# A change to a kernel

A Trainium2 kernel in Tile. Each change is traced through the code before it is run; then its result is given, and at the end why.

## The inputs

From the reference program:

~~~python
D_MODEL = 1024
BATCH = 1
SEQ = 256
DEPTH = 2
HEAD_DIM = 64
A_Q_HEADS = 8
A_KV_HEADS = 2
A_GROUP = A_Q_HEADS // A_KV_HEADS
A_WINDOW = 128
A_BLOCK = 128
B_HEADS = 8
GRID_W = 64
NA_KH = 8
NA_KW = 16
RET_HEADS = 8
RET_DK = D_MODEL // RET_HEADS
RET_DV = 2 * D_MODEL // RET_HEADS
RET_CHUNK = 128
D_FF = 4 * D_MODEL
N_EVEN = (DEPTH + 1) // 2
N_ODD = DEPTH // 2
EVEN_SPLITS = (A_Q_HEADS * HEAD_DIM, A_KV_HEADS * HEAD_DIM, A_KV_HEADS * HEAD_DIM,
               B_HEADS * HEAD_DIM, B_HEADS * HEAD_DIM, B_HEADS * HEAD_DIM)
EVEN_IN = sum(EVEN_SPLITS)
EVEN_MIX = (A_Q_HEADS + B_HEADS) * HEAD_DIM
ODD_SPLITS = (RET_HEADS * RET_DK, RET_HEADS * RET_DK, RET_HEADS * RET_DV, RET_HEADS * RET_DV)
ODD_IN = sum(ODD_SPLITS)
ODD_MIX = RET_HEADS * RET_DV
RMS_EPS = 1e-6
GN_EPS = 1e-5
DEPTH_2 = 1
MOBA_HEADS = 8
MOBA_BLOCK = 256
MOBA_TOPK = 3
MOBA_Q_CHUNK = 8
DSA_HEADS = 8
DSA_TOPK = 256
DSA_Q_CHUNK = 16
IDX_HEADS = 8
IDX_DIM = 64
MEM_LEN = 256
X_HEADS = 4
def setup_inputs(seed=0):
    out = dict(first_inputs(seed))
    for name, value in second_inputs(seed + 1).items():
        if name != "x":
            out[name + "_2"] = value
    return out
def setup_inputs(seed=0):
    import zlib
    import numpy as np
    out = dict(_drawn_inputs(seed))
    spreads = {}
    factors = {'attn_norm_e': 5.679,
     'q_norm_a': 8.0,
     'k_norm_a': 8.0,
     'sink_a': 8.0,
     'q_norm_b': 8.0,
     'k_norm_b': 8.0,
     'rpb_b': 8.0,
     'ret_norm_o': 3.434,
     'ret_gn_o': 7.131,
     'mem_2': 3.498,
     'g_in_2': 8.0,
     'b_merge_2': 8.0,
     'g_mem_2': 8.0,
     'w_mem_kv_2': 3.345,
     'w_up_cross_2': 3.334}
    for name, (base, spread) in spreads.items():
        noise = np.random.default_rng([zlib.crc32(name.encode()), seed]).standard_normal(out[name].shape)
        drawn = base * np.exp(spread * noise) if base else spread * noise
        out[name] = __import__('jax').numpy.asarray(drawn.astype(out[name].dtype))
    for name, factor in factors.items():
        out[name] = (out[name] * factor).astype(out[name].dtype)
    return out
~~~

## The kernel

This version passes the check below. Parts that the changes do not touch are left out, as marked.

~~~python
from contextlib import ExitStack
import numpy as np
import concourse.bass as bass
import concourse.tile as tile
from concourse import mybir
F32 = mybir.dt.float32
F32R = mybir.dt.float32r
AF = mybir.ActivationFunctionType
ALU = mybir.AluOpType
AX = mybir.AxisListType
PSUM = bass.MemoryType.PSUM
P = 128
S = 256
D = 1024
NT = 2
RMS_EPS = 1e-6
GN_EPS = 1e-5
NEG = -1e30
PAD = 32
G_ATTN, G_MLP0, G_MLP1, G_RET, G_GN, G_IN, G_MEM = 0, 8, 16, 24, 32, 48, 56
# ... lines 21 to 28 stand in the diff
def halfway(pool, n, dt, **kw):
    return pool.tile([P, n + 32], dt, **kw)[:, 16:16 + n]
class Pools:
    def __init__(self, tc, ctx, name):
        self.lines = ctx.enter_context(tc.tile_pool(name=name, bufs=1))
        self.mid = ctx.enter_context(tc.tile_pool(name=name + "_h", bufs=1))
        self.rest = ctx.enter_context(tc.tile_pool(name=name + "_s", bufs=1))
    def tile(self, shape, dt, **kw):
        n = 4
        for d in shape[1:]:
            n *= d
        return (self.rest if n % 512 else self.lines).tile(shape, dt, **kw)
    def half(self, n, dt, **kw):
        return halfway(self.mid, n, dt, **kw)
class Task:
    def __init__(self, gen, seq, prio, cond):
        self.gen, self.seq, self.prio, self.cond = gen, seq, prio, cond
class Kernel:
    RAW, WB, LOOK = 4, 5, 3
# ... lines 48 to 55 stand in the diff
        self.smallp = ctx.enter_context(tc.tile_pool(name="small", bufs=1))
        self.smallp.tile([P, PAD], F32, name="pad")
        self.mainp = ctx.enter_context(tc.tile_pool(name="main", bufs=1))
        self.wp = ctx.enter_context(tc.tile_pool(name="wp", bufs=1))
        self.ps = ctx.enter_context(tc.tile_pool(name="ps", bufs=1, space=PSUM))
        self.now = 0.0
        self.free = {"T": 0.0, "A": 0.0, "V": 0.0, "P": 0.0, "D": 0.0}
        self.ready, self.used, self.touch = {}, {}, {}
        self.tasks, self.seq, self.cur = [], 0, None
        self.res = {}
        self.banks = [0.0] * 8
        self.ev = {}
        self.mpool = None
    def spawn(self, gen, delay=0.0, prio=1):
        self.seq += 1
        self.tasks.append(Task(gen, self.seq, prio, ("at", self.now + delay)))
    def fire(self, *keys, at=0.0):
        for k in keys:
            self.ev[k] = at
    def give(self, name, n=1):
        self.res[name] += n
# ... lines 77 to 99 left out
        self.cur = task
# ... lines 101 to 105 left out
        task.cond = y if isinstance(y, tuple) else ("at", self.now + y)
    def drive(self, gen):
        self.spawn(gen, prio=self.FILL)
        while self.tasks:
            ready, later = [], []
            for task in self.tasks:
# ... lines 112 to 117 left out
                prio = task.prio() if callable(task.prio) else task.prio
# ... lines 119 to 126 left out
    def _cols(ap):
        lo = hi = ap.offset % ap.ap[0][0]
        for step, n in ap.ap[1:]:
            lo, hi = lo + min(0, step * (n - 1)), hi + max(0, step * (n - 1))
        return ap.tensor.name, lo, hi
    def _mark(self, table, ap, t, eng):
        name, lo, hi = self._cols(ap)
        table[name] = [w for w in table.get(name, ()) if w[0] < lo or w[1] > hi] + [(lo, hi, t, eng)]
    def _last(self, table, ap, eng):
        name, lo, hi = self._cols(ap)
        t = 0.0
        for a, b, end, e in table.get(name, ()):
            if a <= hi and lo <= b:
                if e == eng:
                    lat = 0.0 if eng == "T" else 0.12
                else:
                    lat = self.LAT if eng == "T" else 0.2 if e == "T" else 0.13
                t = max(t, end + lat)
        return t
# ... lines 146 to 175 left out
    def act(self, out, in_, func, bias=None, scale=1.0, accum_out=None):
        kw = {}
        ins, outs = [in_], [out]
        if bias is not None:
            kw["bias"] = bias
            ins.append(bias)
        if accum_out is not None:
            kw["accum_out"] = accum_out
            outs.append(accum_out)
        if not isinstance(scale, float):
            ins.append(scale)
        cost = self._n(out) / 1200 + 0.093 * (len(ins) + len(outs) - 1) - (0.042 if in_.space == PSUM else 0.0)
        end = yield from self._op("A", cost, outs, ins)
        self.nc.scalar.activation(out, in_, func, scale=scale, **kw)
        return end
    def vtt(self, out, a, b, op):
        end = yield from self._op("V", self._n(out) / 960 + 0.07, [out], [a, b])
        self.nc.vector.tensor_tensor(out, a, b, op=op)
        return end
    def vts(self, out, a, s1, s2, op0, op1=None):
        ptr = [s for s in (s1, s2) if s is not None and not isinstance(s, float)]
        fast = 2 if out.space == a.space else 1
        end = yield from self._op("V", self._n(out) / (960 * fast) + 0.07 + 0.06 * len(ptr), [out], [a] + ptr)
        if op1 is None:
            self.nc.vector.tensor_scalar(out, a, s1, s2, op0)
        else:
            self.nc.vector.tensor_scalar(out, a, s1, s2, op0, op1)
        return end
    def vstt(self, out, a, s, b, op0, op1):
        ptr = [] if isinstance(s, float) else [s]
        end = yield from self._op("V", self._n(out) / 960 + 0.07 + 0.06 * len(ptr), [out], [a, b] + ptr)
        self.nc.vector.scalar_tensor_tensor(out, a, s, b, op0, op1)
        return end
    def vttr(self, out, a, b, scale, init, op0, op1, acc):
        ptr = [] if isinstance(init, float) else [init]
        end = yield from self._op("V", self._n(out) / 960 + 0.08 + 0.06 * len(ptr), [out, acc], [a, b] + ptr)
# ... lines 212 to 214 left out
        end = yield from self._op("V", self._n(out) / 960 + 0.07, [out], [a])
# ... lines 216 to 218 left out
        end = yield from self._op("V", self._n(a) / 960 + 0.07, [out], [a])
# ... lines 220 to 222 left out
        end = yield from self._op("V", self._n(out) * 0.0064 + 0.07, [out], [a])
        self.nc.vector.reciprocal(out, a)
        return end
    def ptt(self, out, a, b, op):
        end = yield from self._op("P", self._n(out) * 0.0021 + 0.1, [out], [a, b])
        self.nc.gpsimd.tensor_tensor(out, a, b, op=op)
        return end
    def rsqrt(self, out, in_, n):
        end = yield from self._op("P", 0.1 + 0.23 + 0.165 * n, [out], [in_])
        self.nc.gpsimd.tensor_tensor(out, in_, self.mhalf[:, :n], op=ALU.pow)
        return end
    def pdma(self, out, in_):
        self.nc.gpsimd.dma_start(out, in_)
        self.free["P"] = max(self.free["P"], self.now) + 1.04
    def mt(self, shape, name, dt=F32, bufs=1):
        n = 4
        for d in shape[1:]:
            n *= d
        pool = self.smallp if n % 2048 else self.mainp
        return pool.tile(shape, dt, name=name, tag=name, bufs=bufs)
    def bank(self):
        return self.ps.tile([P, 512], F32, name="bank", tag="bank", bufs=8)
# ... lines 245 to 249 left out
        self.touch[out.tensor.name] = (self.free["T"], "T")
    def mm(self, out, lhsT, rhs, start, stop, shared=False):
        self.nc.tensor.matmul(out, lhsT, rhs, start=start, stop=stop, skip_group_check=shared)
        n = out.shape[-1]
        self._pe((n if rhs.dtype == F32R else 4 * max(n, P)) / 2400.0 + self.MMC, out)
    def mm3(self, out, xh, xl, wh, wl, start, stop):
        self.mm(out, xh, wh, start, False)
        self.mm(out, xh, wl, False, False)
        self.mm(out, xl, wh, False, stop)
    def transpose(self, out, in_):
        self.nc.tensor.transpose(out, in_, self.ident)
        self._pe(0.107, out)
    def split(self, hi, lo, src, scale=None):
# ... lines 263 to 265 left out
        yield from self.act(hi, src, AF.Copy, scale=scale)
# ... lines 267 to 269 left out
        add = lambda name, n, w=512: seq.extend([(name, w)] * n)
# ... lines 271 to 304 left out
    def load(self, eng, out, in_):
        eng.dma_start(out, in_)
        n = out.shape[0] * self._n(out) * 4
        self.free["D"] += max(n / 360e3, 0.18)
        self._mark(self.ready, out, self.free["D"] + 1.7, "D")
    def w_dma(self, a=None, b=4):
        i = self.wdma
        if i >= len(self.wseq):
            return
        name, w = self.wseq[i]
        n = 4 * w
        src = self.aps[name][self.woff[i]:self.woff[i] + P * n].rearrange("(p f) -> p f", p=P)
        if i not in self.wraw:
            self.wraw[i] = self.wp.tile([P, 2048], F32, name="raw", tag="raw", bufs=self.RAW)
        raw = self.wraw[i]
        if i < 2:
            for k in range(a or 0, b):
                self.load(self.nc.sync, raw[:, k * w:(k + 1) * w], src[:, k * w:(k + 1) * w])
        else:
            self.nc.sync.dma_start(raw[:, :n], src)
            t0 = max(self.free["D"], self.rawfree[i - self.RAW] if i >= self.RAW else 0.0)
            self.free["D"] = t0 + P * n * 4 / 360e3
            self._mark(self.ready, raw, self.free["D"] + 2.2, "D")
        if b == 4:
            self.wdma += 1
# ... lines 330 to 339 left out
    def w_hi(self):
        for n in range(2 * len(self.wseq)):
# ... lines 342 to 346 left out
            raw = self.wraw[n // 2][:, (n % 2) * m:(n % 2 + 1) * m]
            hi = self.w_tile("hi", n)
# ... lines 349 to 352 left out
    def w_lo(self):
        for n in range(2 * len(self.wseq)):
# ... lines 355 to 357 left out
            raw = self.wraw[n // 2][:, (n % 2) * m:(n % 2 + 1) * m]
            hi = self.whi[n]
            lo = self.w_tile("lo", n)
# ... lines 361 to 368 left out
            if n % 2 == 1:
                del self.wraw[n // 2]
                self.rawfree.append(t)
                self.w_dma()
    def w_get(self, h, j, lo=True):
        if h > self.hcur:
            self.hcur, self.hstart = h, max(self.now, self.free["T"])
        yield ("ev", ("w", h, j) if lo else ("hi", h, min(j, len(self.w_parts(h)) - 1)))
        w = self.wseq[h // 2][1]
        js = slice(j * w, (j + 1) * w)
        parts = [v[:, js] for v in (self.whalf[h] if lo else (self.whi[h],))]
        yield ("op", "T", [], parts)
        return parts if lo else parts[0]
    def w_done(self, h):
        while len(self.wfree) <= h:
            del self.whalf[len(self.wfree)], self.whi[len(self.wfree)]
            self.wfree.append(self.free["T"])
    def panel(self, xT, key, task, tmajor=False):
        xh, xl = xT
        yield ("acq", "bank", 2, 1)
        out = [self.bank(), self.bank()]
        h0 = self.wcur
        self.wcur += 4
        w = self.wseq[h0 // 2][1]
# ... lines 393 to 418 stand in the diff
        out = [self.bank(), self.bank()]
        h0 = self.wcur
        self.wcur += 4
        for k0, n in ((0, 2), (2, 2), (4, 4)):
            for f in range(4):
                o = out[f // 2][:, f % 2 * S:(f % 2 + 1) * S]
                fs = slice(f * P, (f + 1) * P)
                for k in range(k0, k0 + n):
                    yield ("ev", (key, 0, k // 4), (key, 1, k // 4))
                    h = h0 + k // 2
                    wh, wl = yield from self.w_get(h, k % 2)
                    self.mm(o, wh[:, fs], xh[:, k, :], k == 0 and f % 2 == 0, False, True)
                    self.mm(o, wh[:, fs], xl[:, k, :], False, False, True)
                    self.mm(o, wl[:, fs], xh[:, k, :], False, k == 7, True)
                    if f == 3 and k % 2 == 1:
                        self.w_done(h)
                    if k == 7 and f % 2 == 1:
                        self.spawn(task(f // 2, out[f // 2]))
    def proj(self, xT, k0, nk, acc, first, last, key, task=None, cmajor=False):
        xh, xl = xT
        for kg in range(0, nk, 4):
            h0 = self.wcur
            self.wcur += 4
            order = [(c, t) for c in range(2) for t in range(NT)]
            end = last and kg + 4 == nk
            if end and not cmajor:
                order = [(c, t) for t in range(NT) for c in range(2)]
            for c, t in order:
                for j in range(4):
                    k = k0 + kg + j
                    yield ("ev", (key, t, k // 4))
                    h = h0 + c * 2 + j // 2
                    wh, wl = yield from self.w_get(h, j % 2)
                    tk = slice(t * P, (t + 1) * P)
                    kx = k % xh.shape[1]
                    self.mm3(acc[t][c], xh[:, kx, tk], xl[:, kx, tk], wh, wl, first and kg + j == 0,
                             last and kg + j == nk - 1)
                    if t == 1 and j % 2 == 1:
                        self.w_done(h)
                    if end and j == 3:
                        self.spawn(task(t, c, acc[t][c]))
    def boundary(self, scale, key, gcol, xT, st):
        def task(t, c, acc):
            if scale is not None:
                yield ("ev", ("r2", t))
            xs = self.x[t][:, c * 512:(c + 1) * 512]
            if scale is None:
                yield from self.vtt(xs, acc, xs, ALU.add)
            else:
                yield from self.vstt(xs, acc, scale[t], xs, ALU.mult, ALU.add)
# ... lines 469 to 475 stand in the diff
        yield ("acq", "nraw", 1)
        yield ("rdy", x[:, c * 512:(c + 1) * 512])
        yield ("acq", "bank", 1)
        ps = self.bank()
        yield ("op", "T", [], [x[:, c * 512:(c + 1) * 512]])
        for j in range(4):
            k = c * 4 + j
# ... lines 483 to 505 stand in the diff
            ms = self.mt([P, 1], f"ms{t}", bufs=2)
            yield from self.vts(ms, ss[t][:, 0:1], ss[t][:, 1:2], 1.0 / D, ALU.add, ALU.mult)
            yield from self.vts(ms, ms, RMS_EPS, None, ALU.add)
            yield from post(t, ms)
        return [ss[0], ss[1], [], [], fin]
    def xT_tiles(self):
        return [self.mt([P, 8, S], n, F32R) for n in ("xh", "xl")]
    def heads_T(self, src, dst, t, key, scale=1.0):
        n = src.shape[1] // P
        yield ("rdy", src)
        yield ("acq", "bank", 1)
        ps = self.bank()
        yield ("op", "T", [], [src])
        for i in range(n):
            self.transpose(ps[:, i * P:(i + 1) * P], src[:, i * P:(i + 1) * P])
        pv = ps[:, :n * P].rearrange("p (i q) -> p i q", i=n)
        end = yield from self.act(dst[:, :n, t * P:(t + 1) * P], pv, AF.Copy, scale=scale)
        self.done(ps)
        self.fire(key, at=end)
    def split_T(self, src, hi, lo, k0, t, key, scale=None):
        n = src.shape[1] // P
        yield ("rdy", src)
        yield ("acq", "bank", 1)
        ps = self.bank()
# ... lines 530 to 534 left out
        else:
            pv = ps[:, :n * P].rearrange("p (i q) -> p i q", i=n)
            hi, lo = (v[:, k0:k0 + n, t * P:(t + 1) * P] for v in (hi, lo))
        end = yield from self.split(hi, lo, pv, scale)
        self.done(ps)
        self.fire(key, at=end)
    def full_head(self, pool, q, kT, v, den, o, col, w, done):
        yield ("acq", "bank", 1)
        ps = self.bank()
# ... lines 544 to 555 left out
        ps = self.bank()
# ... lines 557 to 561 left out
        pT = pool.tile([P, 512], F32, name="pT", tag="pT", bufs=self.hb)
# ... lines 563 to 569 left out
    def even_head(self, pool, q, kT, v, o, j, tab, init, sink=None):
        yield ("acq", "bank", 1)
        ps = self.bank()
# ... lines 573 to 579 left out
        tb = yield from tab()
# ... lines 581 to 602 left out
        ps = self.bank()
# ... lines 604 to 624 left out
    def causal_head(self, pool, qT, kT, v, tabs, den, o, col, done):
        rng = [(0, P), (P, 3 * P)]
        yield ("acq", "bank", 1)
        ps = self.bank()
# ... lines 629 to 640 left out
        ps = self.bank()
# ... lines 642 to 644 left out
        pT = pool.tile([P, 512], F32, name="pT", tag="pT", bufs=self.hb)
# ... lines 646 to 652 left out
    def heads(self, name, n, wait, make, post):
# ... lines 654 to 656 left out
        self.res["hd" + name] = self.hb
        self.res["hn" + name] = 0
        def done():
            self.give("hd" + name)
            self.give("hn" + name)
        for i in range(n):
            yield ("acq", "hd" + name, 1)
            self.spawn(make(i, o, done))
        yield ("acq", "hn" + name, n)
        yield from post(o)
    def run(self):
        nc, aps = self.nc, self.aps
        self.plan()
        x = [self.mt([P, D], f"x{t}") for t in range(NT)]
        self.x = x
        const = self.mt([P, K_MAIN], "const")
        self.cols = self.mt([P, N_COLS], "cols")
# ... lines 674 to 690 stand in the diff
        nc.vector.memset(self.mhalf, -0.5)
        self.kx = self.mt([P, 4, S], "kx")
        self.vx = [self.mt([P, 512], f"vx{t}") for t in range(NT)]
        self.spawn(self.warm(), prio=20)
        self.spawn(self.w_hi())
        self.spawn(self.w_lo())
        self.drive(self.main())
    def warm(self):
        zero = self.vx[1][:, :P]
        self.nc.vector.memset(zero, 0.0)
        zero = zero.bitcast(mybir.dt.bfloat16)
        yield ("acq", "bank", 1)
        ps = self.bank()
# ... lines 704 to 709 stand in the diff
    def main(self):
        self.first()
        yield from self.even()
        yield from self.mlp(0)
        yield from self.odd()
        yield from self.mlp(1)
        yield from self.hybrid()
    def first(self):
        self.r, self.em = [None] * 2, [None] * 2
        def post(t, ms):
            self.r[t] = self.mt([P, 1], f"r{t}", bufs=2)
            yield from self.rsqrt(self.r[t], ms, 1)
            self.em[t] = self.mt([P, 1], f"em{t}")
            end = yield from self.vts(self.em[t], ms, RMS_EPS, None, ALU.mult)
            self.fire(("st", "e", t), at=end)
            return
# ... lines 726 to 762 stand in the diff
            qn = pool.tile([P, 512], F32, name="qn", tag="qn", bufs=2)
            yield from self.act(qn[:, :w], ps[:, :w], AF.Square)
            st = pool.tile([P, 8], F32, name="st", tag="st", bufs=2)
            yield from self.vreduce(st[:, :nh], qn[:, :w].rearrange("p (h d) -> p h d", d=64), ALU.add)
            yield from self.vts(st[:, :nh], st[:, :nh], 1.0 / 64, self.em[t], ALU.mult, ALU.add)
            yield from self.rsqrt(st[:, :nh], st[:, :nh], nh)
            yield from self.vtt(qn[:, :w].rearrange("p (h d) -> p h d", d=64), ps[:, :w].rearrange("p (h d) -> p h d", d=64),
                     vap(st[:, :nh], [[1, nh], [0, 64]]), ALU.mult)
            return qn[:, :w]
        def qk_task(key, nh, dst, scale, vdst=None):
            def task(t, ps):
                yield ("ev", ("st", "e", t))
                yield ("acq", "qn", 1)
                if vdst is not None:
                    yield from self.split(vap(vdst[t][0], [[P, 2], [1, 64]]), vap(vdst[t][1], [[P, 2], [1, 64]]),
                               vap(ps[:, P:], [[64, 2], [1, 64]]), self.r[t])
                qn = yield from qk_norm(ps, t, nh)
                self.done(ps)
                yield from self.heads_T(qn, dst, t, (key, t), scale)
                self.give("qn")
            return task
        def v_task(key, dst, r):
            def task(t, ps):
                yield ("ev", ("st", "m", t))
                end = yield from self.act(dst[t], ps, AF.Copy, scale=r[t])
                self.done(ps)
                self.fire((key, t), at=end)
            return task
        qTa = pool.tile([P, 4, S], F32, name="qTa", tag="qTa")
        kTa = pool.tile([P, 1, S], F32, name="kTa")
        va = [[pool.half(256, F32R, name=f"va{n}{t}") for n in "hl"] for t in range(NT)]
        def pads():
            for v, n in [(v, 1) for t in range(NT) for v in va[t]] + [(v, 4) for t in range(NT) for v in vb[t]]:
                yield from self.act(vap(v[:, 64:], [[192, n], [1, 64]]), vap(self.const[:, K_CM:], [[0, n], [1, 64]]), AF.Copy)
        self.spawn(pads(), 12.0, self.LOW)
        qTb = pool.tile([P, 4, S], F32, name="qTb", tag="qTb")
# ... lines 799 to 805 stand in the diff
            if i == 1:
                yield ("ev", *((("s", j) for j in range(8, 16))))
                if not oT[1]:
                    oT[1] += [pool.tile([P, 4, S], F32R, name="o", tag=n) for n in ("qTa", "qTb")]
            end = yield from self.split(oT[i][0][:, js, :], oT[i][1][:, js, :], o.rearrange("p (j q) -> p j q", j=2))
            self.done(o)
            self.fire(("o4", g), at=end)
            if ("o4", g ^ 1) in self.ev:
                self.fire(("oT", 0, i), ("oT", 1, i), at=end)
        def even_heads():
            self.res["hd"] = self.hb
            for j in range(16):
                if j == 0:
                    yield ("ev", ("qa", 0), ("qa", 1), ("ka", 0), ("ka", 1))
                if j == 8:
                    yield ("ev", "tb", *((n, t) for n in ("qb", "kb", "vb") for t in range(NT)))
                if j % 4 == 0:
                    yield ("acq", "bank", 1, 2)
                    o = self.bank()
                    self.spawn(out_group(j // 4, o))
                yield ("acq", "hd", 1)
                self.spawn(head_a(j, o) if j < 8 else head_b(j - 8, o))
        memT = [pool.tile([P, 8, S], F32R, name=n) for n in ("mh", "ml")]
        rm = [None] * 2
        def mem_post(t, ms):
            rm[t] = pool.tile([P, 1], F32, name=f"rm{t}")
            end = yield from self.rsqrt(rm[t], ms, 1)
            self.fire(("st", "m", t), at=end)
            return
# ... lines 835 to 859 stand in the diff
        self.spawn(even_heads())
        yield from self.panel(self.xT, "xe", qk_task("qb", 8, qTb, gg[:, 1:2]))
        yield from self.panel(self.xT, "xe", qk_task("kb", 8, kTb, 1.0))
        def head_b(h, o):
            rows = slice(64 * (h % 2), 64 * (h % 2) + 64)
            def tab():
                return tb[:, h]
                yield
            vc = slice(h // 2 * 192 + h % 2 * 64, h // 2 * 192 + h % 2 * 64 + P)
            return self.even_head(pool, lambda t: qTb[rows, h // 2, t * P:(t + 1) * P], kTb[rows, h // 2, :],
                                  lambda kt: (vb[kt][0][:, vc], vb[kt][1][:, vc]), o, 8 + h, tab, 3e38)
        def vb_task(t, ps):
            yield ("ev", ("st", "e", t))
            for e in range(2):
                hi, lo = (vap(v[:, e * P:], [[192, 4], [1, 64]]) for v in vb[t])
                end = yield from self.split(hi, lo, vap(ps[:, e * 64:], [[P, 4], [1, 64]]), self.r[t])
            self.done(ps)
            self.fire(("vb", t), at=end)
        yield from self.panel(self.xT, "xe", vb_task)
        def kx_task(t, ps):
            yield ("ev", ("st", "m", t))
# ... lines 881 to 895 left out
        self.r2 = [None] * 2
# ... lines 897 to 902 left out
        self.st = self.stats(post)
        self.xT = self.xT_tiles()
# ... lines 905 to 908 left out
    def _mlp(self, pool, i):
        key = f"m{i}"
# ... lines 911 to 914 left out
            def task(b, ps):
                yield ("acq", "h" + key, 1)
                h = pool.tile([P, 512], F32, name="h", tag="h", bufs=3)
                yield from self.act(h, ps, AF.Relu)
                self.done(ps)
                yield from self.vtt(h, h, h, ALU.mult)
                if j not in hTs:
                    hTs[j] = [pool.tile([P, 4, S], F32R, name=n, tag=n, bufs=2) for n in ("hh", "hl")]
                ks = slice(2 * b, 2 * b + 2)
                end = yield from self.split(hTs[j][0][:, ks, :], hTs[j][1][:, ks, :],
                                            h.rearrange("p (k q) -> p k q", k=2))
                self.fire((key + "h", b, j), at=end)
                self.give("h" + key)
# ... lines 928 to 931 left out
        for j in range(NG):
# ... lines 933 to 935 left out
            if j == NG - 1:
                r2 = self.r2
# ... lines 938 to 945 left out
    def mlp_out(self, hT, acc, first, last, task):
        hh, hl = hT
        h0 = self.wcur
        self.wcur += 4
        order = [(c, t) for c in range(2) for t in range(NT)]
        if last:
            order = [(c, t) for t in range(NT) for c in range(2)]
        for c, t in order:
            for j in range(4):
                h = h0 + c * 2 + j // 2
                wh, wl = yield from self.w_get(h, j % 2)
                tk = slice(t * P, (t + 1) * P)
# ... lines 958 to 977 left out
        self.st = self.stats(post)
        self.xT = self.xT_tiles()
# ... lines 980 to 982 left out
    def _odd(self, pool):
        nc, cols = self.nc, self.cols
        const = pool.tile([P, 768], F32, name="consto")
# ... lines 986 to 1010 left out
        KO = 2 * S + 16
        def qk_task(hp, qk):
            def task(t, ps):
                yield ("acq", "nat", 1)
                nat = pool.tile([P, 512], F32, name="nat", tag="nat", bufs=2)
                yield from self.act(nat, ps, AF.Copy)
                self.done(ps)
                yield from self.split_T(nat, *(vap(v[:, t * P:], [[KO, 2], [S, 2], [1, P]]) for v in qk), None, t,
                                        ("rqk", hp, t))
                self.give("nat")
            return task
        def v_task(hp, vv):
            def task(t, ps):
                yield ("ev", ("st", "o", t))
                end = yield from self.split(vv[t][0], vv[t][1], ps, vs[t])
                self.done(ps)
                self.fire(("rv", hp, t), at=end)
            return task
        def g_task(hp, sg):
            def task(t, ps):
                yield ("ev", ("st", "o", t))
                yield ("acq", "nat", 1)
                th = pool.tile([P, 512], F32, name="th", tag="nat", bufs=2)
                yield from self.act(th, ps, AF.Tanh, scale=hr[t])
                end = yield from self.vstt(sg[t], th, 1.0, ps, ALU.add, ALU.mult)
                self.done(ps)
                self.give("nat")
                self.fire(("rg", hp, t), at=end)
            return task
        def head(hp, hh, qk, vv, sg):
# ... lines 1041 to 1050 left out
            for jt in range(2):
                js = slice(KO + hh * S + jt * P, KO + hh * S + (jt + 1) * P)
                qs = slice(hh * S, (hh + 1) * S)
                self.mm3(ps[:, jt * S:(jt + 1) * S], qk[0][:, js], qk[1][:, js], qk[0][:, qs], qk[1][:, qs], True, True)
            at = pool.tile([P, 512], F32, name="at", tag="at", bufs=2)
# ... lines 1056 to 1132 left out
    def hybrid_input(self):
        const = self.const
# ... lines 1135 to 1145 left out
        self.st = self.stats(post)
        self.xT = self.xT_tiles()
# ... lines 1148 to 1150 left out
    def _hybrid(self, pool):
        nc, aps, const, x = self.nc, self.aps, self.const, self.x
# ... lines 1153 to 1157 left out
        def rope(ps, t, nh, rep=1):
# ... lines 1159 to 1176 left out
            def task(t, ps):
                yield ("ev", ("st", "h", t))
                yield ("acq", "ra", 1)
                a = yield from rope(ps, t, 8)
                self.done(ps)
                yield from self.heads_T(a, dst, t, (key, t), scale)
                self.give("ra")
            return task
        def v_task(key, dst):
            def task(t, ps):
                yield ("ev", ("st", "h", t))
                end = yield from self.act(dst[t], ps, AF.Copy, scale=r[t])
                self.done(ps)
                self.fire((key, t), at=end)
# ... lines 1191 to 1198 left out
            def task(t, ps):
                yield ("ev", ("st", "h", t))
                yield ("acq", "ra", 1)
                th = pool.tile([P, 512], F32, name="th", tag="ra", bufs=2)
                yield from self.act(th, ps, AF.Tanh, scale=hr[t])
                end = yield from self.vstt(sgs[key][t], th, 1.0, ps, ALU.add, ALU.mult)
                self.give("ra")
                self.done(ps)
                self.fire((key, t), at=end)
# ... lines 1208 to 1216 left out
                def task(t, ps, c=c, bc=bc):
                    yield ("ev", ("st", "h", t))
                    g = out[t][c]
                    yield from self.vstt(g, ps, r[t], bc, ALU.mult, ALU.add)
                    self.done(ps)
                    yield from self.act(g, g, AF.Tanh, scale=0.5)
                    self.fire(("mg", br, t, c))
# ... lines 1224 to 1259 left out
        def up(br, key, mg, last=False):
            yT = yTs[key]
            for c in range(2):
                yield ("acq", "bank", 2, 1)
                acc = [self.bank(), self.bank()]
                h0 = self.wcur
                self.wcur += 2
                for t in range(NT):
                    yield ("ev", (key + "y", t))
                    for j in range(4):
                        wh, wl = yield from self.w_get(h0 + j // 2, j % 2)
                        tk = slice(t * P, (t + 1) * P)
# ... lines 1272 to 1297 left out
        def index_task():
# ... lines 1299 to 1314 left out
            for t in range(NT):
                w = P * (t + 1)
                cur = sc[t]
                for rd in range(8):
# ... lines 1319 to 1324 left out
                    cur = nxt
# ... lines 1326 to 1340 left out
        def branch(key, tabs, wait):
# ... lines 1342 to 1349 left out
            self.spawn(self.heads(key, 8, [(key + n, t) for n in "qkv" for t in range(NT)] + wait, head,
# ... lines 1351 to 1380 left out
        def final(t, c, ps):
# ... lines 1382 to 1386 left out
            junk = self.mt([P, 512], "nraw", bufs=2)
# ... lines 1388 to 1399 left out
            for c2 in range(2):
# ... lines 1401 to 1403 left out
                else:
                    yield from self.act(ot, ot, AF.Copy, scale=rt)
                (nc.sync, nc.scalar)[c2].dma_start(aps["out"][t * P:(t + 1) * P, c2 * 512:(c2 + 1) * 512], ot)
            self.fire(("out", t))
        yield from self.proj(uT, 0, 8, acc, True, True, "u", final)
        yield ("ev", ("out", 0), ("out", 1))
def _pack(w, panels, kmajor=False):
# ... lines 1411 to 1415 left out
    for c, g in idx:
        a, b = panels[c]
        blk = w[g * 512:(g + 1) * 512, a:b].reshape(4, P, b - a).transpose(1, 0, 2)
        blocks.append(np.ascontiguousarray(blk).reshape(-1))
    return np.concatenate(blocks)
def _uniform(n, w=512):
    return [(i, i + w) for i in range(0, n, w)]
def _columns(v):
    return np.ascontiguousarray(np.asarray(v).reshape(-1, P).T)
def _constants():
# ... lines 1426 to 1438 stand in the diff
    inv = np.power(np.float32(10000.0), -np.arange(32, dtype=np.float32) * np.float32(2.0) / np.float32(64))
    for t in range(NT):
        ang = ((p + t * P).astype(np.float32) * inv[None, :].astype(np.float32)).astype(np.float64)
        co, si = np.cos(ang), np.sin(ang)
# ... lines 1443 to 1453 stand in the diff
                    (G_MEM, i["g_mem_2"][0])):
        t = _columns(v)
        cols[:, base:base + t.shape[1]] = t
    for base, n in ((C_QA, "q_norm_a"), (C_KA, "k_norm_a"), (C_QB, "q_norm_b"), (C_KB, "k_norm_b")):
        cols[:, base] = np.tile(i[n][0], 2)
    cols[:, C_SINK:C_SINK + 8] = i["sink_a"][0][None, :]
    cols[:, C_DEC:C_DEC + 8] = i["decay_fwd_o"][0][None, :]
# ... lines 1461 to 1470 stand in the diff
                        [(0, 512), (512, 768), (768, 1280), (1280, 1792), (1792, 2304)])
    wo = i["w_out_e"][0]
    oa = wo[:512].reshape(8, 64, D)[A_ORDER].reshape(512, D)
    f["w_out_e"] = _pack(np.concatenate([oa, wo[512:]], 0), _uniform(D), kmajor=True)
    w = i["w_in_o"][0]
    parts = []
    for hp in range(4):
        parts += [w[:, hp * 256:(hp + 1) * 256], w[:, D + hp * 256:D + (hp + 1) * 256],
                  w[:, 2 * D + hp * 512:2 * D + (hp + 1) * 512], w[:, 4 * D + hp * 512:4 * D + (hp + 1) * 512]]
    f["w_in_o"] = _pack(np.concatenate(parts, 1), _uniform(6 * D))
    f["w_out_o"] = _pack(i["w_out_o"][0], _uniform(D), kmajor=True)
    for l in range(2):
        f[f"w_mlp_in{l}"] = _pack(i["w_mlp_in"][l], _uniform(4 * D))
        f[f"w_mlp_out{l}"] = _pack(i["w_mlp_out"][l], _uniform(D), kmajor=True)
    f["w_mem"] = _pack(i["w_mem_kv_2"][0], _uniform(D))
# ... lines 1486 to 1497 left out
def build(nc, arrays, taps=()):
    aps = {n: nc.dram_tensor("in_" + n, a.shape, F32, kind="ExternalInput").ap() for n, a in arrays.items()}
    aps["out"] = nc.dram_tensor("out_0", (S, D), F32, kind="ExternalOutput").ap()
# ... lines 1501 to 1512 left out
~~~

## The check

Each version is built for the chip and then run in the instruction-level simulator with its race detector on. The run must end, and the outputs must be finite and agree with the reference within bounds. A version can fail by a data race, a semaphore race, a deadlock, NaN or inf, wrong values, a read of memory that it has not written, or a refusal by the build. The simulator fills memory that was never written with NaN and refuses most reads of bytes that still belong to an earlier tile. Tile gives a tile its slot at its first write; tiles of one tag take their slots in the order in which the code first writes them, while other ready work may be reordered; a deadlock over slots is found when the kernel is built.

## Change 1, to the kernel above

~~~diff
--- before.py
+++ after.py
@@ -21,8 +21,7 @@
 C_QA, C_KA, C_QB, C_KB, C_SINK, C_DEC = 64, 65, 66, 67, 68, 76
 N_COLS = 92
 K_ID, K_CM, K_CC, K_SS, K_MAIN = 0, 128, 384, 512, 640
-K_DIST, K_WM, K_EVEN = 640, 1024, 1088
-K_DPOS, K_DNEG, N_CONST = 1088, 1472, 1856
+K_DPOS, K_DNEG, N_CONST = 640, 1024, 1408
 A_ORDER = [0, 4, 1, 5, 2, 6, 3, 7]
 def vap(ap, dims):
     return bass.AP(ap.tensor, ap.offset, [ap.ap[0]] + [list(d) for d in dims])
@@ -48,8 +47,7 @@
     URG, LAT, MMC = 3.5, 0.3, 0.0035
     HB, EB = 3, 4
     MEM, BIAS = 14.0, 30.0
-    SC = (3,)
-    DMA0, X1, FINE, XP = 1.5, 2, 4, 8
+    DMA0, FINE = 1.5, 4
     FILL, LOW, IDLE = 9, 5, 7
     def __init__(self, ctx, tc, aps, taps=None):
         self.tc, self.nc, self.aps, self.ctx = tc, tc.nc, aps, ctx
@@ -393,26 +391,40 @@
         order = [(t, k) for k0, n in ((0, 2), (2, 2), (4, 4)) for t in range(NT) for k in range(k0, k0 + n)]
         if tmajor:
             order = [(t, k) for t in range(NT) for k in range(8)]
-        order = [(t, k, 3) for t, k in order]
-        if h0 == 0:
-            order = [(t, k, n) for t in range(NT) for k0 in (0, 4) for n in (1, 2) for k in range(k0, k0 + 4)]
-        for t, k, n in order:
+        for t, k in order:
             yield ("ev", (key, t, k // 4))
             h = h0 + k // 2
             o, tk = out[t][:, :w], slice(t * P, (t + 1) * P)
-            if n == 1:
-                wh = yield from self.w_get(h, k % 2, False)
-                self.mm(o, xh[:, k, tk], wh, k == 0, False)
-                continue
             wh, wl = yield from self.w_get(h, k % 2)
-            if n == 3:
-                self.mm(o, xh[:, k, tk], wh, k == 0, False)
-            self.mm(o, xh[:, k, tk], wl, False, False)
-            self.mm(o, xl[:, k, tk], wh, False, k == 7)
+            self.mm3(o, xh[:, k, tk], xl[:, k, tk], wh, wl, k == 0, k == 7)
             if t == 1 and k % 2 == 1:
                 self.w_done(h)
             if k == 7:
                 self.spawn(task(t, out[t]))
+    def first_panel(self, xT, key, task):
+        xh, xl = xT
+        yield ("acq", "bank", 2, 1)
+        out = [self.bank(), self.bank()]
+        self.wcur += 4
+        for step in range(9):
+            if step < 8:
+                k = step
+                yield ("ev", (key + "h", k))
+                wh = yield from self.w_get(k // 2, k % 2, False)
+                for t in range(NT):
+                    self.mm(out[t], xh[:, k, t * P:(t + 1) * P], wh, k == 0, False)
+            if step > 0:
+                k = step - 1
+                yield ("ev", (key + "l", k))
+                wh, wl = yield from self.w_get(k // 2, k % 2)
+                for t in range(NT):
+                    tk = slice(t * P, (t + 1) * P)
+                    self.mm(out[t], xh[:, k, tk], wl, False, False)
+                    self.mm(out[t], xl[:, k, tk], wh, False, k == 7)
+                    if k == 7:
+                        self.spawn(task(t, out[t]))
+                if k % 2 == 1:
+                    self.w_done(k // 2)
     def panel_T(self, xT, key, task):
         xh, xl = xT
         yield ("acq", "bank", 2, 1)
@@ -469,7 +481,25 @@
             self.done(acc)
             yield from self.norm_half(self.x[t], t, c, key, gcol, xT, st)
         return task
-    def norm_half(self, x, t, c, key, gcol, xT, st, scalar=False):
+    def gain_split(self, src, k, key, gcol, xT):
+        hi, lo = (v[:, k, :] for v in xT)
+        g = self.cols[:, gcol + k:gcol + k + 1]
+        end = yield from self.act(hi, src, AF.Copy, scale=g)
+        self.fire((key + "h", k), at=end)
+        end = yield from self.vstt(lo, src, g, hi.bitcast(F32), ALU.mult, ALU.subtract)
+        self.fire((key + "l", k), at=end)
+        if k % 4 == 3:
+            self.fire((key, 0, k // 4), (key, 1, k // 4), at=end)
+    def square_half(self, x, t, c, st, junk):
+        yield from self.act(junk, x[:, c * 512:(c + 1) * 512], AF.Square, accum_out=st[t][:, c:c + 1])
+        self.give("nraw")
+        st[2 + t].append(c)
+        if len(st[2 + t]) == 2:
+            yield from st[4](t)
+    def squares(self, x, t, c, st):
+        yield ("acq", "nraw", 1)
+        yield from self.square_half(x, t, c, st, self.mt([P, 512], "nraw", bufs=2))
+    def norm_half(self, x, t, c, key, gcol, xT, st):
         xh, xl = xT
         ks = slice(c * 4, c * 4 + 4)
         tk = slice(t * P, (t + 1) * P)
@@ -483,23 +513,13 @@
             self.transpose(ps[:, j * P:(j + 1) * P], x[:, k * P:(k + 1) * P])
         raw = self.mt([P, 512], "nraw", bufs=2)
         g = self.cols[:, gcol + c * 4:gcol + c * 4 + 4]
-        if scalar:
-            for k in range(4):
-                js = slice(k * P, (k + 1) * P)
-                yield from self.act(raw[:, js], ps[:, js], AF.Copy, scale=g[:, k:k + 1])
-        else:
-            yield from self.vtt(raw.rearrange("p (k q) -> p k q", k=4), ps.rearrange("p (k q) -> p k q", k=4),
-                                vap(g, [[1, 4], [0, P]]), ALU.mult)
+        yield from self.vtt(raw.rearrange("p (k q) -> p k q", k=4), ps.rearrange("p (k q) -> p k q", k=4),
+                            vap(g, [[1, 4], [0, P]]), ALU.mult)
         self.done(ps)
         end = yield from self.split(xh[:, ks, tk], xl[:, ks, tk], raw.rearrange("p (k q) -> p k q", k=4))
         self.fire((key, t, c), at=end)
         self.cur.prio = self.LOW
-        junk = raw
-        yield from self.act(junk, x[:, c * 512:(c + 1) * 512], AF.Square, accum_out=st[t][:, c:c + 1])
-        self.give("nraw")
-        st[2 + t].append(c)
-        if len(st[2 + t]) == 2:
-            yield from st[4](t)
+        yield from self.square_half(x, t, c, st, raw)
     def stats(self, post):
         ss = [self.mt([P, 2], f"ss{t}", bufs=2) for t in range(NT)]
         def fin(t):
@@ -674,17 +694,21 @@
         self.ident = const[:, K_ID:K_ID + P]
         self.const = const
         self.res["nraw"] = 2
+        self.evctx = ExitStack()
+        self.evpool = Pools(self.tc, self.evctx, "ev")
+        xT = self.evpool.tile([P, 8, 384], F32, name="tb", tag="tb").rearrange("p h k -> p (h k)")[:, :8 * S]
+        self.xTraw = xT = xT.rearrange("p (k q) -> p k q", k=8)
         self.free["D"] = self.DMA0
-        self.load(nc.scalar, self.ident, aps["const"][:, :P])
-        self.load(nc.sync, x[0][:, :512], aps["x"][0:P, :512])
+        self.load(nc.scalar, xT[:, 0:2], aps["xT"][:, 0:2])
+        self.w_dma(0, 2)
         self.load(nc.scalar, self.cols, aps["cols"])
-        self.load(nc.sync, x[0][:, 512:], aps["x"][0:P, 512:])
-        self.w_dma()
-        self.w_dma(0, self.X1)
-        self.load(nc.sync, x[1][:, :512], aps["x"][P:2 * P, :512])
-        self.load(nc.sync, x[1][:, 512:], aps["x"][P:2 * P, 512:])
-        self.w_dma(self.X1, 4)
-        self.load(nc.sync, const[:, P:], aps["const"][:, P:K_MAIN])
+        self.load(nc.sync, xT[:, 2:4], aps["xT"][:, 2:4])
+        self.w_dma(2, 4)
+        self.load(nc.sync, xT[:, 4:8], aps["xT"][:, 4:8])
+        self.w_dma(0, 4)
+        for t in range(NT):
+            self.load(nc.sync, x[t], aps["x"][t * P:(t + 1) * P, :])
+        self.load(nc.sync, const, aps["const"][:, :K_MAIN])
         for _ in range(self.RAW - 2):
             self.w_dma()
         self.mhalf = self.mt([P, 16], "mhalf")
@@ -704,6 +728,8 @@
         yield 1.4
         while self.hcur < 3:
             yield ("op", "T", [], [])
+            if self.hcur >= 3:
+                break
             self.nc.tensor.matmul(ps[:, :256], zero[:, :P], zero[:, :256], start=True, stop=True)
             self._pe(0.213 if self.now < 7 else 0.11, ps)
         self.done(ps)
@@ -726,37 +752,28 @@
             yield
         st = self.stats(post)
         self.xT = self.xT_tiles()
+        for k in range(8):
+            self.spawn(self.gain_split(self.xTraw[:, k, :], k, "xe", G_ATTN, self.xT))
         for t in range(NT):
             for c in range(2):
-                self.spawn(self.norm_half(self.x[t], t, c, "xe", G_ATTN, self.xT, st, 2 * t + c in self.SC),
-                           prio=(1, self.XP)[t])
+                self.spawn(self.squares(self.x[t], t, c, st), prio=self.LOW)
     def even(self):
-        with ExitStack() as ctx:
-            yield from self._even(Pools(self.tc, ctx, "ev"))
+        with self.evctx:
+            yield from self._even(self.evpool)
     def _even(self, pool):
         nc, aps, cols = self.nc, self.aps, self.cols
         self.res["qn"] = 2
         self.hb = self.EB
-        const = pool.tile([P, K_EVEN - K_MAIN], F32, name="conste")
-        nc.sync.dma_start(const, aps["const"][:, K_MAIN:K_EVEN])
-        dist, wmask = const[:, K_DIST - K_MAIN:K_DIST - K_MAIN + 384], const[:, K_WM - K_MAIN:K_WM - K_MAIN + 64]
         gg = pool.tile([P, 2], F32, name="gg")
         for i, (cq, ck) in enumerate(((C_QA, C_KA), (C_QB, C_KB))):
             yield from self.vstt(gg[:, i:i + 1], cols[:, cq:cq + 1], 0.125, cols[:, ck:ck + 1], ALU.mult, ALU.mult)
         nsink = pool.tile([P, 8], F32, name="nsink")
         yield from self.vts(nsink, cols[:, C_SINK:C_SINK + 8], -1.0, None, ALU.mult)
-        tb = pool.tile([P, 8, 6 * 64], F32, name="tb")
+        tb = pool.tile([P, 8, 384], F32, name="tb", tag="tb")
         def bias_tables():
-            rp = aps["rpb"]
-            for r2 in range(2):
-                src = bass.AP(rp.tensor, rp.offset + r2 * 48 * 64 * P + 63, [[P - 1, 64], [64 * P, 48], [1, 64]])
-                self.pdma(tb[r2 * 64:(r2 + 1) * 64].rearrange("p h (j k) -> p (h j) k", k=64), src)
-            yield 15.0
-            wm = vap(wmask, [[0, 12], [1, 64]])
-            for h in range(0, 8, 2):
-                tv = tb[:, h:h + 2].rearrange("p h (j k) -> p (h j) k", k=64)
-                yield from self.ptt(tv, tv, wm, ALU.add)
-            self.fire("tb", at=self._last(self.ready, tb, "T"))
+            self.pdma(tb.rearrange("p h k -> p (h k)"), aps["rpb"])
+            yield 8.0
+            self.fire("tb", at=self.now)
         self.spawn(bias_tables(), self.BIAS, self.LOW)
         def qk_norm(ps, t, nh):
             w = nh * 64
@@ -799,7 +816,15 @@
         kTb = pool.tile([P, 4, S], F32, name="kTb")
         vb = [[pool.half(768, F32R, name=f"vb{n}{t}") for n in "hl"] for t in range(NT)]
         oT = [[pool.tile([P, 4, S], F32R, name=f"o{n}0") for n in "hl"], []]
-        self.res["pT"], self.res["tab"] = 2, 2
+        self.res["pT"], self.res["tab"] = 2, 3
+        tabs = {}
+        def distances():
+            for j in range(8):
+                yield ("acq", "tab", 1)
+                tabs[j] = pool.tile([P, 384], F32, name="tab", tag="tab", bufs=3)
+                self.pdma(tabs[j], aps["dist"][A_ORDER[j]])
+                self.fire(("tab", j), at=self.now + 3.0)
+        self.spawn(distances(), 12.0, self.LOW)
         def out_group(g, o):
             yield ("ev", *((("pv", j) for j in range(4 * g, 4 * g + 4))))
             i, js = g // 2, slice(2 * (g % 2), 2 * (g % 2) + 2)
@@ -835,25 +860,29 @@
             yield
         def mem_task():
             st = self.stats(mem_post)
-            for t in range(NT):
+            def fetch(src):
                 mem = pool.tile([P, D], F32, name="mem", tag="mem", bufs=1)
-                nc.sync.dma_start(mem, aps["mem"][t * P:(t + 1) * P, :])
+                nc.sync.dma_start(mem, src)
                 self.free["D"] = max(self.free["D"], self.now) + 1.5
                 self._mark(self.ready, mem, self.free["D"] + 2.2, "D")
+                return mem
+            for t in range(NT):
+                mem = fetch(aps["mem"][t * P:(t + 1) * P, :])
                 for c in range(2):
-                    self.cur.prio = self.LOW
-                    yield from self.norm_half(mem, t, c, "xm", G_MEM, memT, st)
+                    yield from self.squares(mem, t, c, st)
+            for c in range(2):
+                mem = fetch(aps["memT"][:, c * D:(c + 1) * D]).rearrange("p (k q) -> p k q", k=4)
+                for k in range(4):
+                    yield from self.gain_split(mem[:, k, :], c * 4 + k, "xm", G_MEM, memT)
         self.spawn(mem_task(), self.MEM, self.LOW)
-        yield from self.panel(self.xT, "xe", qk_task("qa", 8, qTa, gg[:, 0:1]), tmajor=True)
+        yield from self.first_panel(self.xT, "xe", qk_task("qa", 8, qTa, gg[:, 0:1]))
         yield from self.panel(self.xT, "xe", qk_task("ka", 2, kTa, 1.0, va))
         def head_a(j, o):
             h, n = A_ORDER[j], j % 2
             rows, vc = slice(64 * n, 64 * n + 64), slice(64 * n, 64 * n + P)
             def tab():
-                yield ("acq", "tab", 1)
-                tile_ = pool.tile([P, 384], F32, name="tab", tag="tab", bufs=2)
-                yield from self.vts(tile_, dist, -(2.0 ** -(h + 1)), None, ALU.mult)
-                return tile_
+                yield ("ev", ("tab", j))
+                return tabs.pop(j)
             return self.even_head(pool, lambda t: qTa[rows, j // 2, t * P:(t + 1) * P], kTa[rows, 0, :],
                                   lambda kt: (va[kt][0][:, vc], va[kt][1][:, vc]), o, j, tab,
                                   nsink[:, h:h + 1], cols[:, C_SINK + h:C_SINK + h + 1])
@@ -1426,13 +1455,7 @@
     c = np.zeros((P, N_CONST), np.float32)
     p = np.arange(P)[:, None]
     c[:, K_ID:K_ID + P] = np.eye(P)
-    d = np.abs(np.arange(384)[None, :] - P - p)
-    c[:, K_DIST:K_DIST + 384] = np.where(d <= 128, d, 1e30)
     c[:, K_CM + P:K_CM + 2 * P] = np.where(np.arange(P)[None, :] <= p, 0.0, NEG)
-    qc = p % 64
-    st = np.clip(qc - 8, 0, 48)
-    kc = np.arange(64)[None, :]
-    c[:, K_WM:K_WM + 64] = np.where((kc >= st) & (kc < st + 16), 0.0, NEG)
     diff = np.arange(384)[None, :] - P - p
     c[:, K_DPOS:K_DPOS + 384] = np.maximum(diff, 0)
     c[:, K_DNEG:K_DNEG + 384] = np.maximum(-diff, 0)
@@ -1443,11 +1466,22 @@
         c[:, K_CC + t * 64:K_CC + (t + 1) * 64] = np.concatenate([co, co], 1)
         c[:, K_SS + t * 64:K_SS + (t + 1) * 64] = np.concatenate([-si, si], 1)
     return c
+def _bias(rpb):
+    r2, qc = np.arange(P)[:, None, None] // 64, np.arange(P)[:, None, None] % 64
+    row, kc = np.arange(6)[None, :, None], np.arange(64)[None, None, :]
+    first = np.clip(qc - 8, 0, 48)
+    inside = (kc >= first) & (kc < first + 16)
+    vals = rpb[:, 5 - r2 + row, np.clip(kc - qc + 15, 0, 30)].transpose(1, 0, 2, 3)
+    return np.where(inside[:, None], vals, np.float32(NEG)).reshape(P, 8 * 384)
 def _layout(inputs):
     i = {k: np.asarray(v) for k, v in inputs.items()}
     f = {}
     f["x"] = i["x"][0]
     f["mem"] = i["mem_2"][0]
+    f["xT"] = f["x"].T.reshape(8, P, S).transpose(1, 0, 2)
+    f["memT"] = f["mem"].T.reshape(8, P, S).transpose(1, 0, 2).reshape(P, 8 * S)
+    d = np.abs(np.arange(384)[None, :] - P - np.arange(P)[:, None])
+    f["dist"] = np.where(d <= 128, d, 1e30)[None] * -(2.0 ** -(np.arange(8)[:, None, None] + 1.0))
     cols = np.zeros((P, N_COLS), np.float32)
     for base, v in ((G_ATTN, i["attn_norm_e"][0]), (G_MLP0, i["mlp_norm"][0]), (G_MLP1, i["mlp_norm"][1]),
                     (G_RET, i["ret_norm_o"][0]), (G_GN, i["ret_gn_o"][0]), (G_IN, i["g_in_2"][0]),
@@ -1461,10 +1495,7 @@
     cols[:, C_DEC + 8:C_DEC + 16] = i["decay_bwd_o"][0][None, :]
     f["cols"] = cols
     f["const"] = _constants()
-    rpb = np.zeros((2, 8, 6, P), np.float32)
-    for r2 in range(2):
-        rpb[r2, :, :, 48:79] = i["rpb_b"][0][:, 5 - r2:11 - r2, :]
-    f["rpb"] = np.tile(rpb, 64)
+    f["rpb"] = _bias(i["rpb_b"][0])
     w = i["w_in_e"][0]
     qa = w[:, :512].reshape(D, 8, 64)[:, A_ORDER].reshape(D, 512)
     f["w_in_e"] = _pack(np.concatenate([qa, w[:, 512:]], 1),
~~~

### Trace

1. Hunks in order.
- Constants: `K_DIST`, `K_WM`, `K_EVEN` go; `K_DPOS, K_DNEG, N_CONST = 640, 1024, 1408`.
- Class constants: `SC`, `X1`, `XP` go.
- `panel` loses its h0==0 order; `first_panel` is new (2 PSUM banks, weight halves 0..3).
- `gain_split`, `square_half`, `squares` are new; `norm_half` loses `scalar`.
- `run`: `evpool` opens early, raw transposed x sits in tag "tb", and the DMA order changes.
- `warm`: an extra break.
- `first`: eight `gain_split` tasks and four `squares`.
- `_even`: "conste" goes, `tb` comes by one DMA, "tab" has 3 buffers filled by DMA, and mem is read both plain and transposed.
- Host: `_bias`, "xT", "memT", "dist".

2. Constants. `_odd` has a [P, 768] tile, and 1408 - 640 = 768; formerly 1856 - 1088 = 768. `c[:, K_DPOS:K_DPOS + 384]` fills 640..1023 and `K_DNEG` fills 1024..1407. The DMA in `_odd` is among the left-out lines; if it named `K_EVEN` the name would be gone, but no printed line does so.

3. Initial weight DMAs. `w_dma(0, 2)`: i = 0, k = 0, 1, and b = 2 leaves `wdma` at 0. `w_dma(2, 4)`: same raw tile through `if i not in self.wraw`, k = 2, 3, then `wdma` = 1. `w_dma(0, 4)`: i = 1, all four quarters, `wdma` = 2. The loop adds RAW - 2 = 2 entries. Raw 0 and 1 are fully written.

4. Raw xT. The tile is [P, 8, 384] = 3072 elements; the view takes 2048 as 8 x 256. DMAs cover k 0:2, 2:4 and 4:8, so every k is written. Host: `x.T.reshape(8, P, S).transpose(1, 0, 2)` puts feature k*128+p at [p, k, :], the layout that the transposes produced.

5. Does the second "tb" tile overwrite the first too early? Both have shape [P, 8, 384] and 12288 bytes, a multiple of 512, so both go to the `lines` pool under one tag with one slot. The second takes its slot at its first write, `self.pdma(tb.rearrange(...), aps["rpb"])`, spawned with delay `BIAS` = 30. The last readers of the first are the eight `gain_split` tasks, spawned in `first` at default priority and needing only xT and `cols`. They are written out far ahead of that DMA, so the release precedes it and Tile orders the DMA behind the reads. The slot has no cycle.

6. `gain_split` for k = 0: ACT writes `hi` = Copy(src * g) in F32R; DVE writes `lo = src*g - hi`, with `hi.bitcast(F32)`. All operands are SBUF and start at partition 0, so the quadrant hazard that the Trainium skill states for two SBUF inputs does not arise. g is `cols[:, 0+k]`, the per-feature gain for partition p, as `_columns` lays it out. For mem g is `cols[:, 56+k]`, which `G_MEM` fills.

7. Do the group events fire early? At k = 3 the code fires `(key, 0, 0)` and `(key, 1, 0)`, while tasks 0..2 are separate and might be later. Later "xe" panels wait on these keys alone. However `first_panel` waits on `(key + "l", k)` for k = 0..7 and main does not reach the "ka" panel until it returns, so all pieces are emitted by then. For "xm" the pieces run in sequence in one task, so k = 3 follows 0..2.

8. `first_panel`. Step 0: hi of k = 0 into both banks with start. Step 1: hi of k = 1, then lo of k = 0. Step 2: hi of k = 2 (half 1), lo of k = 1, then `w_done(0)`; half 0 has no later use, since step 3 uses hi 3 and lo 2 in half 1. Step 8: lo of k = 7, where `xl, wh` carries stop, each task is spawned after its own stop, then `w_done(3)`. Each k adds xh*wh, xh*wl and xl*wh once per t. Each bank has one group and one start, so the has_written clearing stays within its own bank.

9. Could the two-half overlap starve weights? At most halves h and h+1 are held together; `WB` = 5. The former order held halves 0 and 1 through four hi steps. `w_done` comes in order 0, 1, 2, 3. The slots suffice as far as printed; the body of `w_hi` is partly left out.

10. `squares`. It acquires one "nraw", takes the tile, and `square_half` gives it back after the ACT. `st[2 + t]` reaches length 2 after c = 0 and 1, then `fin` and `post` fire `("st", "e", t)`. x[t] is loaded whole in `run`. The `qk_task` holds its bank until that event, but the squares need no bank, so no circle forms. `mhalf` is set before `drive`.

11. mem. One slot, four fetches: mem 0, mem 1, memT half 0, memT half 1. Every read of a fetch is issued in the same task before the next fetch, so each release is ahead of the next fetch's DMA. The sync queue may stall on a release, but the awaited ACT and DVE work was issued earlier and does not depend on later weights.

12. "tab". `distances` acquires one of three and DMAs `dist[A_ORDER[j]]`, [128, 384]; head j waits for `("tab", j)` and pops it. Tab 3 needs one give from heads 0..2, which already have theirs. The give sits in left-out lines of `even_head`; it was paired with the old acquire in `tab()`, and one acquire per a-head remains. Values: d * -(2^-(h+1)) with 1e30 outside, the old `vts`.

13. `_bias`. Old element: 63 + 127*qc + kc modulo 128, less 48, gives kc - qc + 15; the new index is the same. Row 5 - r2 + j agrees. qc = 0 gives 15..30 and qc = 63 gives 0..15, so the clip never alters an inside value. Shapes: (8, P, 6, 64) transposed to (P, 8, 6, 64), mask (P, 1, 1, 64), reshaped to 3072 columns. Outside is NEG, where 0 + NEG stood.

14. Does a dtype slip? `dist` is float64 on the host and `xT` is a strided view, while `build` declares F32. The end of `_layout` is left out, so a conversion there cannot be confirmed; this is the remaining open point.

15. Space: "conste" frees 1792 bytes and one more "tab" costs 1536, so the total falls. `const` is loaded whole before `drive`, so `ident` and `K_CM` are written before any reader.

16. `warm` breaks when `hcur` reaches 3, which step 6 sets; it then releases its bank. It ends.

17. Weighing: no printed line yields a race, a cycle or a wrong value. The riskiest new access is the reuse of the "tb" slot, closed by the early gain-split readers against the DMA delayed by `BIAS`. The residue is the host dtype and unseen uses of dropped names. The forecast is a pass.

Verdict before the run: it passes the check (chance of passing: 84 in 100).

### Result

The version passed the check. It also gave the right result on a Trainium2 chip.

## Why change 1 passed

A near version produced NaN or inf:

~~~text
NonfiniteError: vx1_109 has 56 nan elements, 0.1708984375%
~~~

From that version to this one:

~~~diff
--- before.py
+++ after.py
@@ -729,5 +729,5 @@
         while self.hcur < 3:
             yield ("op", "T", [], [])
-            if self.hcur == 3:
+            if self.hcur >= 3:
                 break
             self.nc.tensor.matmul(ps[:, :256], zero[:, :P], zero[:, :256], start=True, stop=True)
~~~

The riskiest place was `warm`. Its operand is not a private tile: `zero = self.vx[1][:, :P]`, zeroed once and read as bfloat16. The task runs at `prio=20` and stops at `yield ("op", "T", [], [])`. While it is held there, `w_get` goes on raising `hcur`, and `vx1` can receive its real values. The `while` test was made before that pause, so only the test after it counts. `if self.hcur >= 3:` leaves at any later value, so no warm matmul is written behind the real data.

With `if self.hcur == 3:` a task resumed at a larger value passes the test and writes one more matmul. Tile orders it after the write, so no race is reported; it reads float32 bytes as bfloat16, where some halves form NaN patterns.

The message fits: 56 elements at 0.1708984375% make 32768, which is 128 x 256, the bfloat16 view `zero[:, :256]`, not the 128 x 512 float32 tile. The exact `hcur` at resumption is not printed; likely it was well past 3. The rule comes from the code: a condition tested before a yield, if it can change during the yield and what runs after the yield is safe only while it holds, must be tested again after it, with a test that holds for every value the counter can have by then.

The trace in hindsight. The forecast was right, but the trace closed the real risk for the wrong reason. Step 16 says "`warm` breaks when `hcur` reaches 3": false. The test runs only on resumption, and the near version's NaN shows resumption at another value; the step never noted that `zero` aliases `vx1`.

Step 9's "held halves 0 and 1 through four hi steps" falls short: `w_done` ran only under `t == 1`, so all of t = 0 went by with halves 0 to 3 held.

Step 13's "where 0 + NEG stood" is false at places outside the window whose index kc - qc + 15 still lies in 0..30, such as qc = 32, kc = 20: there the old code added `NEG` to a real bias. In float32 -1e30 absorbs a bias of ordinary size, so the values still agree.

Steps 2, 9, 12 and 14 leaned on left-out lines. The pass settles their doubts: the host dtype, the dropped names, the "tab" give and the weight slots.

To carry over. When a change adds an exit test after a yield in a low-priority filler task, check that it holds for every value the counter may have reached by resumption, and who may by then have written the tile the filler borrows.
